# A change to a kernel

A Trainium2 kernel in raw Bass. Each change is traced through the code before it is run; then its result is given, and at the end why.

## The inputs

From the reference program:

~~~python
D_MODEL = 1024
BATCH = 1
SEQ = 256
DEPTH = 4
DEC_BATCH = 8
DEC_SEQ = 1
PAST_LEN = 2048
PAGE_SIZE = 128
N_MIXERS = 3
D_FF = 4 * D_MODEL
RMS_EPS = 1e-6
NEG_BIG = -1e30
GDN_HEADS = 8
GDN_DK = D_MODEL // GDN_HEADS
GDN_DV = D_MODEL // GDN_HEADS
GDN_KEY = GDN_HEADS * GDN_DK
GDN_VAL = GDN_HEADS * GDN_DV
GDN_CONV_CH = 2 * GDN_KEY + GDN_VAL
GDN_IN = GDN_CONV_CH + GDN_VAL + 2 * GDN_HEADS
CONV_W = 4
GDN_CHUNK = 64
ML_HEADS = 4
ML_DV = D_MODEL // ML_HEADS
ML_DK = ML_DV // 2
ML_IN = ML_HEADS * (2 * ML_DK + ML_DV) + D_MODEL + 2 * ML_HEADS
ML_CHUNK = 64
GATE_CAP = 15.0
RW_HEAD = 64
RW_HEADS = D_MODEL // RW_HEAD
RW_DECAY_LORA = 64
RW_A_LORA = 64
RW_GATE_LORA = 160
RW_GN_EPS = 64e-5
N_GDN_LAYERS = (DEPTH + 2) // 3
N_MLSTM_LAYERS = (DEPTH + 1) // 3
N_RWKV_LAYERS = DEPTH // 3
kernel_name = "hybrid_gdn_mlstm_rwkv7_decode_step"
~~~

The reference program's inputs, by name, type and shape:

~~~text
x_prompt: float32 [1, 256, 1024]
x_sample: float32 [8, 1, 1024]
state_gdn_conv: float32 [2, 8, 3, 3072]
state_gdn_S: float32 [2, 8, 8, 128, 128]
state_mlstm_C: float32 [1, 8, 4, 128, 256]
state_mlstm_n: float32 [1, 8, 4, 128]
state_mlstm_m: float32 [1, 8, 4]
state_rwkv_shift: float32 [1, 8, 1024]
state_rwkv_S: float32 [1, 8, 16, 64, 64]
norm_mix: float32 [4, 1024]
norm_ffn: float32 [4, 1024]
norm_final: float32 [1024]
gdn_w_in: float32 [2, 1024, 4112]
gdn_conv_w: float32 [2, 3072, 4]
gdn_a_log: float32 [2, 8]
gdn_dt_bias: float32 [2, 8]
gdn_norm_w: float32 [2, 128]
gdn_w_out: float32 [2, 1024, 1024]
ml_w_in: float32 [1, 1024, 3080]
ml_b_if: float32 [1, 8]
ml_norm_w: float32 [1, 1024]
ml_w_out: float32 [1, 1024, 1024]
rw_mu: float32 [1, 6, 1024]
rw_w_rkv: float32 [1, 3, 1024, 1024]
rw_w_o: float32 [1, 1024, 1024]
rw_w0: float32 [1, 1024]
rw_w1: float32 [1, 1024, 64]
rw_w2: float32 [1, 64, 1024]
rw_a0: float32 [1, 1024]
rw_a1: float32 [1, 1024, 64]
rw_a2: float32 [1, 64, 1024]
rw_g1: float32 [1, 1024, 160]
rw_g2: float32 [1, 160, 1024]
rw_k_k: float32 [1, 1024]
rw_k_a: float32 [1, 1024]
rw_r_k: float32 [1, 16, 64]
rw_lnx_w: float32 [1, 1024]
rw_lnx_b: float32 [1, 1024]
ffn_w1: float32 [4, 1024, 4096]
ffn_w2: float32 [4, 4096, 1024]
~~~

## The kernel

This version passes the check below. Parts that the changes do not touch are left out, as marked.

~~~python
import concourse.bass as bass
from concourse import mybir
from contextlib import ExitStack
import math
F32 = mybir.dt.float32
F32R = mybir.dt.float32r
ALU = mybir.AluOpType
ACT = mybir.ActivationFunctionType
AX = mybir.AxisListType
P = 128
D = 1024
KT = D // P
SEQ = 256
NS = 8
T = SEQ + NS
C = 128
FF = 4 * D
DEPTH = 4
GH = 8
MH = 4
RH = 16
UNIT = 256
UT = UNIT // P
RING = 5
LEVELS64 = 6
NEG = -1.0e30
GATE_CAP = 15.0
HD = 64
W_SCALE = math.exp(-0.5)
ML_SCALE = P ** -0.5
RMS_EPS = 1e-6
RW_GN_EPS = 64e-5
LN_DK = math.log(P)
RW_LN_SHIFT = 10.0 * math.log(2.0)
VEC_LOADS = 13
SPLITS = 4
# ... lines 37 to 42 stand in the diff
class Slots:
    def __init__(self, parts):
        self.parts = parts
    def __getitem__(self, at):
        return self.parts[at[1]][:, at[2]]
class Pair:
    def __init__(self, hi, lo):
        self.hi, self.lo = hi, lo
    def __getitem__(self, at):
        return (self.hi, self.lo)[at[2]]
class Counts:
    def __init__(self):
        self.waited, self.given, self.handed = {}, {}, {}
        self.tiles = self.units = self.parts = 0
    def seen(self, sem, n=1):
        self.waited[sem] = self.waited.get(sem, 0) + n
        return self.waited[sem]
    def up(self, sem, n=1):
        self.given[sem] = self.given.get(sem, 0) + n
        return n
    def own(self, sem):
        return self.given.get(sem, 0)
    def expect(self, sem, n=1):
        self.handed[sem] = self.handed.get(sem, 0) + n
        return self.handed[sem]
def flat(ap, n):
    names = "abcd"[:len(ap.shape)]
    v = ap.rearrange(" ".join(names) + " -> (" + " ".join(names) + ")")
    return v.rearrange("(r n) -> r n", n=n)
def hybrid_trunk(nc, a, o):
    ctx = ExitStack()
    with ctx:
# ... lines 75 to 79 left out
        hn = sb("hn", [P, KT, T])
# ... lines 81 to 86 left out
        ones = sb("ones", [P, P])
# ... lines 88 to 100 left out
        rstd = sb("rstd", [P, 2, T])
# ... lines 102 to 119 left out
        four_banks = ctx.enter_context(nc.psum_tensor("ps0", [P, 4 * 512], F32))
        ps = [four_banks[:, 512 * i:512 * (i + 1)] for i in range(4)]
# ... lines 122 to 126 left out
        S6 = {1: tri[:, 0], 2: tri[:, 2], 3: tri[:, 3],
              4: hn[:].rearrange("p k t -> p (k t)")[:, 0:D].rearrange("p (h v) -> p h v", h=GH)}
# ... lines 129 to 133 left out
        WT = hn[:].rearrange("p k t -> p (k t)")[:, 0:24 * HD].rearrange("p (c g h i) -> p c g h i", c=3, g=2, h=4)
        rsm = rstd[:].rearrange("p a t -> p (a t)")
# ... lines 136 to 158 left out
        ms_ev = semaphore("ms_ev")
# ... lines 160 to 165 left out
        sq_ok = semaphore("sq_ok")
# ... lines 167 to 184 left out
        rstd_ok = semaphore("rstd_ok")
# ... lines 186 to 212 left out
        x_upd = semaphore("x_upd")
# ... lines 214 to 272 left out
        ms_mm = semaphore("ms_mm")
# ... lines 274 to 302 left out
        x_T = semaphore("x_T")
# ... lines 304 to 334 left out
        vec_in = semaphore("vec_in")
# ... lines 336 to 354 left out
        qs_ok = semaphore("qs_ok")
# ... lines 356 to 376 left out
        ssq_ok = qs_ok
# ... lines 378 to 388 left out
        def A(i, n=1):
            return acts[:, 8 * i:8 * (i + n), :]
# ... lines 391 to 405 left out
        def rowbuf(i, nrow, ncol):
            return acts[0:nrow, 8 * i:, :].rearrange("p a b -> p (a b)")[:, 0:ncol]
# ... lines 408 to 413 left out
        trows = rowbuf(5, 96, 3 * P)
        swin = rowbuf(7, P, 24 * NS * 4).rearrange("p (n s j) -> p n s j", n=24, s=NS)
# ... lines 416 to 465 left out
        lo = [rt(T) for _ in range(2)]
# ... lines 467 to 482 left out
        MV = [rt(512).rearrange("p (s k) -> p s k", s=NS) for _ in range(2)]
# ... lines 484 to 490 left out
        shrow = rowbuf(2, 1 + NS, D)
# ... lines 492 to 500 left out
        mixer_lo = on("mixer_lo", [P, KT, T], "hn")
        MVM, krow_m, vrow_m = (nc.alloc_sbuf_tensor_at(n, [P, w], F32R, offset=place["tri"] + 4 * at)
                               for n, w, at in (("mvm", NS * 2 * P, 0), ("krow_m", P, 3520), ("vrow_m", 2 * P, 3648)))
        MVS = nc.alloc_sbuf_tensor_at("mvs", [P, 2, D], F32R, offset=place["hn"])
# ... lines 505 to 510 left out
        w_mout = Slots([on("w_mout0", [P, 2, KT, P], "hn"), on("w_mout1", [P, 2, KT, P], "acts", 3 * KT),
# ... lines 512 to 531 left out
        y_row = hn[:].rearrange("p k t -> p (k t)")[:, 0:2 * D].rearrange("p (t n) -> p t n", t=2)
        ys_row, g_row = vkf[0:NS, 0:D], vkf[:, D:2 * D]
        y_sq = trif[:, 0:24 * P]
        y_part = rstd[:, 0, 0:8].rearrange("p (t u) -> p t u", t=2)
        ys_part = rstd[0:NS, 0, 8:10]
        y_rs, ys_rs = rstd[:, 0, 10:12], rstd[0:NS, 0, 12:13]
# ... lines 538 to 585 left out
        for i in range(DEPTH):
# ... lines 587 to 591 left out
            elif i % 3 == 1:
# ... lines 593 to 606 left out
        for n, (copies, _) in enumerate(units):
            loads[n % RING] += len(copies)
            wloads.append(loads[n % RING])
        y_tile = made[lin_rdy] - KT
        def y_bank(n):
            return ps[(y_tile + n) % 8]
        Y_SMP = (3, 5)
        block = ctx.enter_context(nc.Block())
        def bc(ap, n, axis):
            shape = list(ap.shape)
            return ap.unsqueeze(axis).broadcast_to(shape[:axis] + [n] + shape[axis:])
        def four_times(ap):
            return bc(ap.rearrange("p (h n) -> p h n", h=4)[:, :, 0:NS], 4, 2)
        def bcl(h, n):
            return ident[0:n, h:h + 1].broadcast_to([n, P])
        def state_stores(i):
            return 16 * (0, GH, GH, GH + NP, 2 * GH + NP)[i + 1]
        def prompt_stores(i):
            return 16 * (i // 3 + 1) if i % 3 == 0 else 16 * (NS + MH + 3)
        @block.sync
        def _(sp):
# ... lines 628 to 633 stand in the diff
                        sp.wait_ge(su_ev, 3 + q)
                        sp.dma_start(o["rS_s"][0, :, 2 * q:2 * q + 2].rearrange("s h v k -> (h v) s k"), rS[:, q]).then_inc(
                            ss_out, 16)
                for j, first in enumerate(gdn_out):
                    if n == first + RING:
                        for i in range(GH):
                            h = OUTER[i][0]
                            sp.wait_ge(op_ev, 48 * j + 2 * i + 2)
                            sp.dma_start(o["gdn_S_s"][j, :, h].rearrange("s k v -> k s v"),
                                         st[:].rearrange("p (s h) d -> p h s d", h=GH)[:, h]).then_inc(ss_out, 16)
                if n >= RING:
                    used, value = units[n - RING][1]
                    sp.wait_ge(used, value)
# ... lines 647 to 652 stand in the diff
                sp.dma_start(o["y_p"][0, t * P:(t + 1) * P, :], y_row[:, t, :]).then_inc(y_out, 16)
            sp.wait_ge(yg_ok, 9)
            sp.dma_start(o["y_s"][:, 0, :], ys_row).then_inc(y_out, 16)
        @block.tensor
        def _(pe):
            count = Counts()
            last_read = {}
            def mm(out, lhsT, rhs, start=True, stop=True):
                return nc.tensor.matmul(out, lhsT, rhs, start=start, stop=stop)
            def tp(out, in_):
                n = in_.shape[0]
                return nc.tensor.transpose(out, in_, ident[0:n, 0:n])
            def norm(sq, summed=0, b=7):
                pe.wait_ge(*last_read[b])
                if summed:
                    pe.wait_ge(ssq_ok, count.seen(ssq_ok))
                    last = mm(ps[b][:, 0:T], ones[:], sq[:, 0, :], True, summed == KT)
                    count.seen(sq_ok, summed)
                for k in range(summed, KT):
                    pe.wait_ge(sq_ok, count.seen(sq_ok))
                    last = mm(ps[b][:, 0:T], ones[:], sq[:, k, :], k == 0, k == KT - 1)
                last.then_inc(ms_mm, count.up(ms_mm))
                last_read[b] = ms_ev, count.expect(ms_ev)
# ... lines 676 to 765 left out
            def low_product(tile, lo, k):
                out, w_hi, _ = tile
                return mm(out, w_hi[:, k, :], lo[:, k, :], False, k == KT - 1)
            def tile_done(last):
                last.then_inc(lin_rdy, count.up(lin_rdy))
                last_read[count.tiles % 8] = x_upd, count.expect(x_upd)
                count.parts += 1
                count.tiles += 1
            def split_out(hi, lo, begun):
                for _ in range(begun, KT):
# ... lines 776 to 842 left out
            def gdn(j):
# ... lines 844 to 851 left out
                def conv_states():
                    pe.wait_ge(crow_in, count.seen(crow_in, 16))
                    for h in range(2):
                        b = 4 + h
                        pe.wait_ge(*last_read[b])
                        for n in range(12):
                            last = tp(ps[b][:, 24 * n:24 * n + 24], rowbuf(5, 24, 3 * D)[:, (12 * h + n) * P:(12 * h + n + 1) * P])
# ... lines 859 to 880 left out
                def sum_squares():
# ... lines 882 to 889 left out
                    mm(ps[b][:, T:T + GH * NS], ones[:], qk_s).then_inc(sums_mm, count.up(sums_mm))
# ... lines 891 to 912 left out
                def decay_exponents():
# ... lines 914 to 923 left out
                    mm(ps[b][:, 64:96], ones[0:2 * GH, :], glm[0:2 * GH, :])
# ... lines 925 to 981 left out
                def sample_norm():
# ... lines 983 to 985 left out
                    mm(ps[b][:, 0:GH * NS], ones[:], E6[:, 0]).then_inc(on_mm, count.up(on_mm))
                    last_read[b] = on_ev, count.expect(on_ev)
                def outer_products(n, parts=(0, 1)):
                    h, _, *banks = OUTER[n]
# ... lines 990 to 1130 left out
            def mlstm(j):
# ... lines 1132 to 1151 left out
                def cumulate_forget():
# ... lines 1153 to 1157 left out
                    mm(ps[b][0:MH, C:SEQ], f[0], ones[:], True, False)
# ... lines 1159 to 1163 left out
                    mm(ps[b2][:, 4:8], ones[:], f[0], True, False)
# ... lines 1165 to 1178 left out
                def sample_rows():
# ... lines 1180 to 1182 left out
                    mm(ps[b][:, 0:64], ones[:], msm[:, 3:5].rearrange("p a b -> p (a b)"))
# ... lines 1184 to 1214 left out
                split_linear(mlstm_hi, mixer_lo, 3 * D, lambda n: mx_ev if n < RAW else ml_ev, hnl_ok, banks=4,
                             raw=(hn_split[:, 0], hn_split[:, 1]),
                             hooks={0.5: lambda: norm(hn, KT - 2), 0: sample_normalisers, 2.5: gates, 4: gates_to_columns, 5: cumulate_forget, 8.5: sample_gates, 8: sample_rows,
# ... lines 1218 to 1221 left out
                def sample_norm():
# ... lines 1223 to 1225 left out
                    sq = msm[:, 14:16].rearrange("p a (b s) -> p (a b) s", s=NS).rearrange("p (h r) s -> p h r s", r=2)
                    for r in range(2):
                        last = mm(ps[b][:, 0:MH * NS], ones[:], sq[:, :, r, :], r == 0, r == 1)
# ... lines 1229 to 1326 left out
            def rwkv(j):
# ... lines 1328 to 1374 left out
                for h in range(2):
                    b = h
                    pe.wait_ge(*last_read[b])
                    for k in range(4):
                        last = tp(ps[b][0:1 + NS, k * P:(k + 1) * P], hn[:, 4 * h + k, SEQ - 1:T])
# ... lines 1380 to 1420 left out
                def sum_key_squares(q0):
                    for q in range(q0, q0 + 4):
# ... lines 1423 to 1425 left out
                        mm(ps[b][:, 0:T], pair[:], hn[:, q, :]).then_inc(kk_mm, count.up(kk_mm))
# ... lines 1427 to 1515 left out
                def bonus(q, b):
# ... lines 1517 to 1519 left out
                    mm(ps[b][:, 0:T], pair[:], hn[:, q, :]).then_inc(gn3_mm, count.up(gn3_mm))
# ... lines 1521 to 1526 left out
                def first_fill(n):
# ... lines 1528 to 1530 left out
                    elif n < 18:
                        token_major((7, 5, 1)[(n - 12) // 2], 0, n % 2, b)
                    elif n < 22:
                        gram(5, 1, n - 18, b)
                    elif n < 28:
# ... lines 1536 to 1594 left out
                def chain_part(l, i):
# ... lines 1596 to 1604 left out
                    elif i == 1:
                        solved(0, c, 7)
                    elif i == 2:
# ... lines 1608 to 1665 left out
                for k in range(4, KT):
                    last = low_product(tile1, gdn_hi, k)
                tile_done(last)
                split_out(gout_hi, gdn_hi, 2)
            def shift_states():
                pe.wait_ge(shin_in, count.seen(shin_in, 16))
                b = 2
                pe.wait_ge(*last_read[b])
                for k in range(KT):
                    last = tp(ps[b][:, k * NS:(k + 1) * NS], shin[:, k * P:(k + 1) * P])
                last.then_inc(shT_mm, count.up(shT_mm))
                last_read[b] = shT_ev, count.expect(shT_ev)
            def final_rows(u):
                for n in (2 * u, 2 * u + 1):
                    pe.wait_ge(*last_read[(y_tile + n) % 8])
                    for t in range(2):
                        at = t * 2 * P + n % 2 * P
                        last = tp(y_bank(2 * u)[:, at:at + P], x[:, n, t * P:(t + 1) * P])
                last.then_inc(y_mm, count.up(y_mm))
                if u % 2:
# ... lines 1686 to 1692 stand in the diff
                for t in range(2):
# ... lines 1694 to 1708 stand in the diff
                             hooks={1: lambda: final_rows(0), 2: lambda: final_rows(1)} if i == DEPTH - 1 else {2: shift_states} if i == 1 else ())
            final_rows(2)
            final_rows(3)
        @block.scalar
        def _(ac):
            count = Counts()
            def act(out, in_, f, bias=0.0, scale=1.0):
                return nc.scalar.activation(out, in_, f, bias=bias, scale=scale)
            def exp_ln_table():
                nc.scalar.preload_act_table_set("natural_log_exp_and_others")
            def c(i, n=P):
                return cst[0:n, i:i + 1]
            def rsqrt(out, tmp, in_, eps, scale, evac, done, exp_bias=None, power=-0.5):
                act(tmp, in_, ACT.Ln, bias=eps, scale=scale).then_inc(evac, count.up(evac))
                ac.wait_ge(evac, count.own(evac))
                act(out, tmp, ACT.Exp, bias=exp_bias if exp_bias is not None else 0.0, scale=power).then_inc(
                    done, count.up(done))
            def norm(sq, i, early=0):
                if early:
                    gate_weights_hi(GH)
                for k in range(KT):
                    if i == 2 and k >= KT - 2:
                        for s in range(3 if k == KT - 2 else 1):
                            key_weights_hi(s if k == KT - 2 else 3)
                    if early and k == KT - 1:
                        ac.wait_ge(lin_rdy, count.tiles)
                        weight_hi()
                    ac.wait_ge(x_upd, count.seen(x_upd))
# ... lines 1737 to 1744 stand in the diff
                gate_weights_hi(MH)
                for k in range(KT):
                    if k == KT - 2:
                        for _ in range(LEAD):
                            weight_hi()
                    ac.wait_ge(x_upd, count.seen(x_upd))
                    act(hn_split[:, 0, k, :], x[:, k, :], ACT.Copy, scale=vec1[:, V_MIX + KT + k:V_MIX + KT + k + 1]).then_inc(
                        hnh_ok, count.up(hnh_ok))
                    act(hn[:, k, :], x[:, k, :], ACT.Square).then_inc(sq_ok, count.up(sq_ok))
                weight_hi()
                ac.wait_ge(ms_mm, count.seen(ms_mm))
                rsqrt(rstd[:, 1, :], rstd[:, 0, :], ps[7][:, 0:T], c(EPS), 1.0 / D, ms_ev, rstd_ok)
            def key_weights_hi(k):
                n = parts[count.parts][0]
                if k == 0:
                    for m in range(n, n + KT // UT):
                        ac.wait_ge(w_in[m % RING], 16 * wloads[m])
                act(w_key[k].rearrange("p (u n) -> p u n", u=KT // UT), ring[:, n % RING:n % RING + KT // UT, k, :],
                    ACT.Copy).then_inc(whi_ok, count.up(whi_ok))
                count.parts += 1
            def weight_hi():
                n, t, _, space = parts[count.parts]
                ac.wait_ge(w_in[n % RING], 16 * wloads[n])
                if count.parts >= SPLITS:
                    used, value = parts[count.parts - SPLITS][2]
                    ac.wait_ge(used, value)
                act(space[:, count.parts % SPLITS, 0], ring[:, n % RING, :, t * P:(t + 1) * P],
                    ACT.Copy).then_inc(whi_ok, count.up(whi_ok))
                count.parts += 1
# ... lines 1774 to 1776 left out
            def mixer_hi(hi, weights=()):
                for k in range(KT):
                    ac.wait_ge(hn_ok, count.seen(hn_ok))
                    act(hi[:, k, :], hn[:, k, :], ACT.Copy).then_inc(hnh_ok, count.up(hnh_ok))
                    if k in weights:
                        weight_hi()
            def row_squares(u):
                ac.wait_ge(y_mm, count.seen(y_mm))
                for t in range(2):
                    last = nc.scalar.activation(y_sq[:, 2 * P * (2 * u + t):2 * P * (2 * u + t + 1)], y_bank(2 * u)[:, t * 2 * P:(t + 1) * 2 * P], ACT.Square,
                                                accum_out=y_part[:, t, u:u + 1])
                last.then_inc(osqr_ok, count.up(osqr_ok))
                if u % 2:
                    ac.wait_ge(y_mm, count.seen(y_mm))
                    last = nc.scalar.activation(y_sq[0:NS, 16 * P + 4 * P * (u // 2):20 * P + 4 * P * (u // 2)], y_bank(Y_SMP[u // 2])[0:NS, :], ACT.Square,
                                                accum_out=ys_part[:, u // 2:u // 2 + 1])
                    last.then_inc(osqr_ok, count.up(osqr_ok))
            def out_projection(i):
                count.tiles += KT
                for k in range(KT):
                    if k < KT - 1:
                        if k == 4 and i == 1:
                            ac.wait_ge(sts_out, 16 * MH)
                        elif k == 4 and i != 2:
                            ac.wait_ge(ss_out, state_stores(i))
                        weight_hi()
# ... lines 1803 to 1805 left out
                    ac.wait_ge(x_upd, count.seen(x_upd))
                    act(hn_split[:, 0, k, :], x[:, k, :], ACT.Copy, scale=vec1[:, V_FFN + KT * i + k:V_FFN + KT * i + k + 1]).then_inc(
                        hnh_ok, count.up(hnh_ok))
                    act(A(7)[:, k, :], x[:, k, :], ACT.Square).then_inc(sq_ok, count.up(sq_ok))
            def mlp(i):
                for n in range(FF // P):
                    if n == 5:
                        exp_ln_table()
                        ac.wait_ge(ms_mm, count.seen(ms_mm))
                        rsqrt(rstd[:, 1, :], rstd[:, 0, :], ps[7][:, 0:T], c(EPS), 1.0 / D, ms_ev, rstd_ok, power=-1.0)
# ... lines 1816 to 1822 left out
                    act(h1_split[:, 0, n, :], relu[:, n % 4, :], ACT.Square).then_inc(h1h_ok, count.up(h1h_ok))
                    weight_hi()
                count.seen(h1_ok, 4)
                for n in range(FF // P - LEAD):
                    weight_hi()
                    if i == DEPTH - 1 and n in (17, 25):
                        row_squares(n // 8 - 2)
                count.tiles += KT
            def invert64(fill, x_, z_):
                def turned_half(h):
                    ac.wait_ge(Q_mm, count.seen(Q_mm))
                    act(z_[:, 8 * h:8 * h + 8, :], ps[4 + h][:].rearrange("p (m c) -> p m c", m=8), ACT.Copy).then_inc(
                        P_ev, count.up(P_ev))
                def new_half(dst, h):
                    ac.wait_ge(Q_mm, count.seen(Q_mm))
                    act(dst[:, 8 * h:8 * h + 8, :].rearrange("p (q a) c -> p a q c", a=2), bank_pair(h), ACT.Copy).then_inc(
                        P_ev, count.up(P_ev))
                for l in range(LEVELS64):
                    for h in range(2):
                        if l:
                            turned_half(h)
                        if (l, h) in fill:
                            fill[l, h]()
                    for h in range(2):
                        if l:
                            new_half(x_ if l < LEVELS64 - 1 else z_, h)
                        if (l, 2 + h) in fill:
# ... lines 1850 to 1857 stand in the diff
                def gate_logs():
                    ac.wait_ge(gp_in, count.seen(gp_in, 32))
                    act(gp[:, 2:3], gp[:, 0:1], ACT.Exp)
                    ac.wait_ge(gabs_ok, count.seen(gabs_ok))
                    gates = (slice(0, GH), slice(32, 32 + GH))
                    for r in gates:
                        last = act(rows[r, 0, 0:T], rows[r, 1, 0:T], ACT.Exp, scale=-1.0)
                    last.then_inc(ac_step, count.up(ac_step))
                    ac.wait_ge(ac_step, count.own(ac_step))
                    for r in gates:
                        last = act(rows[r, 0, 0:T], rows[r, 0, 0:T], ACT.Ln, bias=cst[r, ONE:ONE + 1])
                    last.then_inc(gln_ok, count.up(gln_ok))
                def silu_tile(n):
                    ac.wait_ge(taps_ok, count.seen(taps_ok))
                    to = rows_of(n // GH, n % GH)
                    act(to, stage[:, n % 4, :].rearrange("p (a b t) -> p a b t", a=2, b=2), ACT.Silu).then_inc(ac_step, count.up(ac_step))
                    if n < 16:
                        ac.wait_ge(ac_step, count.own(ac_step))
                        act(A(5, 2)[:, n, 0:SEQ].rearrange("p (a b t) -> p a b t", a=2, b=2), to, ACT.Square)
                ac.wait_ge(cw_in, 16 * (j + 1))
                for n in range(32):
# ... lines 1879 to 1888 left out
                    if n < 32 - LEAD:
                        weight_hi()
# ... lines 1891 to 1894 left out
                    if n == 19:
# ... lines 1896 to 1898 left out
                        act(A(5, 2)[:, 0:16, SEQ:T], acts[:, 0:16, SEQ:T], ACT.Square).then_inc(l2sq_ok, count.up(l2sq_ok))
                    if n == 26:
                        ac.wait_ge(sconv_ok, count.seen(sconv_ok))
                        act(acts[:, 16:24, SEQ:T], acts[:, 16:24, SEQ:T], ACT.Silu)
                        exp_ln_table()
# ... lines 1904 to 1919 left out
                exp_ln_table()
# ... lines 1921 to 1927 left out
                def sample_squares():
                    ac.wait_ge(ot_ev, count.seen(ot_ev))
                    act(E6[:, 0].rearrange("p (h s) -> p h s", h=GH), A(4)[:, :, SEQ:T], ACT.Square).then_inc(osq_ok, count.up(osq_ok))
# ... lines 1931 to 1940 left out
                def sample_norm():
                    ac.wait_ge(on_mm, count.seen(on_mm))
                    rsqrt(E6[:, 1], E6[:, 1], ps[6][:, 0:GH * NS], c(EPS), 1.0 / P, on_ev, on_ok)
# ... lines 1944 to 1959 left out
                def evacuate(c_):
                    ac.wait_ge(od_mm, count.seen(od_mm))
                    for hh in range(4):
                        cut = slice(hh * P, (hh + 1) * P)
                        last = nc.scalar.activation(osq(c_)[:, cut], ps[6 + c_ % 2][:, cut], ACT.Square, accum_out=oss(c_)[:, hh:hh + 1])
# ... lines 1965 to 1967 left out
                def output_norm(c_):
                    ac.wait_ge(ac_step, count.own(ac_step))
                    act(oss(c_), oss(c_), ACT.Ln, bias=c(EPS), scale=1.0 / P).then_inc(ac_step, count.up(ac_step))
# ... lines 1971 to 1976 left out
                weight_hi()
                solved_values(2)
                solved_values(3)
                weight_hi()
# ... lines 1981 to 1998 left out
                weight_hi()
                weight_hi()
                out_projection(3 * j)
            def mlstm(j):
# ... lines 2003 to 2012 left out
                def gate_logs():
                    exp_ln_table()
# ... lines 2015 to 2020 left out
                for n in range(RAW, 24):
# ... lines 2022 to 2032 left out
                    if n < 24 - LEAD:
                        weight_hi()
# ... lines 2035 to 2038 left out
                exp_ln_table()
# ... lines 2040 to 2054 left out
                def squares_of(h):
                    ac.wait_ge(mden_mm, count.seen(mden_mm))
                    for c in range(2):
                        last = nc.scalar.activation(ml_sq[:, c, :], ps[3 + c][:, 0:2 * P], ACT.Square,
# ... lines 2059 to 2078 left out
                rsqrt(msm[:, 18], msm[:, 18], ps[3][:, 0:MH * NS], c(EPS), 1.0 / (2 * P), on_ev, on_ok)
                for h in range(MH):
                    if h + 1 < MH:
                        weights_of(h + 1)
                    if h == 2:
                        weight_hi()
# ... lines 2085 to 2087 left out
                    if h == 2:
                        weight_hi()
# ... lines 2090 to 2095 left out
                weight_hi()
                weight_hi()
                out_projection(1)
            def rwkv(j):
# ... lines 2100 to 2123 left out
                exp_ln_table()
# ... lines 2125 to 2129 left out
                def key_squares(q0):
                    for q in range(q0, q0 + 4):
                        ac.wait_ge(kkr_ok, count.seen(kkr_ok))
                        act(hn[:, q, :], A(6)[:, q, :], ACT.Square).then_inc(kksq_ok, count.up(kksq_ok))
                def key_norms(q0):
                    for q in range(q0, q0 + 4):
                        ac.wait_ge(kk_act, count.seen(kk_act))
                        act(hn[:, q, :], hn[:, q, :], ACT.Ln, scale=2.0 ** 20).then_inc(ac_step, count.up(ac_step))
                        ac.wait_ge(ac_step, count.own(ac_step))
                        act(hn[:, q, :], hn[:, q, :], ACT.Exp, bias=c(RW_SHIFT), scale=-0.5).then_inc(
# ... lines 2140 to 2145 left out
                for n in range(KT):
# ... lines 2147 to 2159 left out
                    elif n in (0, 2):
# ... lines 2161 to 2163 left out
                        if n:
                            weight_hi()
                            weight_hi()
                    elif n in (3, 4):
                        key_norms(4 * n - 12)
                    elif n == 5:
                        states_to_keys(0)
                        weight_hi()
                for n in range(KT):
                    tile(7, n)
                    if n < KT - 3:
                        weight_hi()
                    if n == 0:
                        states_to_keys(4)
                    elif n == 1:
# ... lines 2179 to 2193 left out
                def first_fill(n):
# ... lines 2195 to 2198 left out
                    elif 22 <= n < 28:
# ... lines 2200 to 2227 left out
                def chain_part(l, i):
                    if i == 0:
                        new_sums(6)
                    elif i == 1:
                        solved(7)
                    elif i == 3:
# ... lines 2234 to 2237 left out
                def square(q):
                    ac.wait_ge(cent_mm, count.seen(cent_mm))
                    act(A(7)[:, q, :], ps[4 + q % 2][:, 0:T], ACT.Square).then_inc(gsq_ok, count.up(gsq_ok))
                def deviation(q):
                    ac.wait_ge(gn2_mm, count.seen(gn2_mm))
                    rsqrt(A(7)[:, q, :], A(7)[:, q, :], ps[6 + q % 2][:, 0:T], c(RW_EPS), 1.0 / HD, gn2_ev, grs_ok)
# ... lines 2244 to 2246 left out
                for c_ in range(4):
                    new_sums(0)
                    square(c_)
                    solved(1)
                    deviation(c_)
                    outputs(1, c_, 3)
                    if c_:
                        output_hi(c_ - 1)
                    weight_hi()
                for q in range(4, NP + 1):
                    if q < NP:
                        square(q)
                    if q == 4:
                        output_hi(3)
                    if q > 4:
                        deviation(q - 1)
                    if q == 5:
                        final_state(1, 2)
                for k in range(4, KT):
                    output_hi(k)
                out_projection(2)
                ac.wait_ge(rp_out, count.seen(rp_out, 16))
            at = 0
# ... lines 2270 to 2285 stand in the diff
                mlp(i)
            count.seen(x_upd, KT)
            row_squares(2)
            row_squares(3)
            ac.wait_ge(yg_ok, 5)
            rsqrt(y_rs, y_rs, y_rs, c(EPS), 1.0 / D, ms_ev, rstd_ok)
            ac.wait_ge(rstd_ok, count.own(rstd_ok))
            for t in range(2):
                part = y_row[:, t, 0:6 * P]
                act(part, part, ACT.Copy, scale=y_rs[:, t:t + 1]).then_inc(y_ev, count.up(y_ev))
            ac.wait_ge(yg_ok, 8)
            rsqrt(ys_rs, ys_rs, ys_rs, c(EPS, NS), 1.0 / D, ms_ev, rstd_ok)
        @block.vector
        def _(dv):
            count = Counts()
            def tt(out, in0, in1, op):
                return nc.vector.tensor_tensor(out, in0, in1, op)
            def ts(out, in0, s0, op0, s1=None, op1=None):
                if op1 is None:
                    return nc.vector.tensor_scalar(out, in0, s0, None, op0)
                return nc.vector.tensor_scalar(out, in0, s0, s1, op0, op1)
            def stt(out, in0, s, op0, in1, op1):
                return nc.vector.scalar_tensor_tensor(out=out, in0=in0, scalar=s, in1=in1, op0=op0, op1=op1)
# ... lines 2309 to 2314 stand in the diff
                    if hi is not None and k > 1:
                        mixer_lo_tile(hi, k - 2)
# ... lines 2317 to 2324 stand in the diff
                    mixer_lo_tile(hi, KT - 2)
                    mixer_lo_tile(hi, KT - 1)
                if first:
                    gate_weights_lo(GH)
            def scaled_residual_tile(n):
                count.tiles += 1
                dv.wait_ge(lin_rdy, count.tiles)
                tt(h1[:, n % 2, :], ps[(count.tiles - 1) % 8][:, 0:T], rstd[:, 1, :], ALU.mult).then_inc(dv_step, count.up(dv_step))
                dv.wait_ge(dv_step, count.own(dv_step))
                tt(x[:, n, :], x[:, n, :], h1[:, n % 2, :], ALU.add).then_inc(x_upd, count.up(x_upd))
            def residual_tile(n):
                count.tiles += 1
                dv.wait_ge(lin_rdy, count.tiles)
                tt(x[:, n, :], x[:, n, :], ps[(count.tiles - 1) % 8][:, 0:T], ALU.add).then_inc(x_upd, count.up(x_upd))
            def key_weights_lo(k):
                n = parts[count.parts][0]
                count.parts += 1
                dv.wait_ge(whi_ok, count.parts)
                four = slice(n % RING, n % RING + KT // UT)
                tt(ring_lo[:, four, k, :], ring[:, four, k, :], w_key[k].rearrange("p (u n) -> p u n", u=KT // UT),
                   ALU.subtract).then_inc(wlo_ok, count.up(wlo_ok))
            def weight_lo():
                n, t, _, space = parts[count.parts]
                count.parts += 1
                dv.wait_ge(whi_ok, count.parts)
                hi, lo = (space[:, (count.parts - 1) % SPLITS, i] for i in range(2))
                tt(lo, ring[:, n % RING, :, t * P:(t + 1) * P], hi, ALU.subtract).then_inc(
                    wlo_ok, count.up(wlo_ok))
# ... lines 2353 to 2355 left out
            def mixer_lo_tile(hi, k):
                dv.wait_ge(hnh_ok, count.seen(hnh_ok))
                tt(mixer_lo[:, k, :], hn[:, k, :], hi[:, k, :], ALU.subtract).then_inc(hnl_ok, count.up(hnl_ok))
# ... lines 2359 to 2376 left out
            def mlp(i):
# ... lines 2378 to 2388 left out
                for n in range(FF // P):
# ... lines 2390 to 2398 left out
                    if n % 8 >= 6:
                        if n == 6:
                            dv.wait_ge(rstd_ok, count.seen(rstd_ok))
# ... lines 2402 to 2446 left out
            def gdn(j):
# ... lines 2448 to 2575 left out
                def add_outer(n):
                    h, _, *banks = OUTER[n]
# ... lines 2578 to 2648 left out
            def mlstm(j):
# ... lines 2650 to 2655 left out
                def raw_tile(n):
                    dv.wait_ge(lin_rdy, count.tiles + n + 1)
                    tt(acts[:, n, :], ps[n % 4][:, 0:T], rstd[:, 1, :], ALU.mult).then_inc(mx_ev, count.up(mx_ev))
                norm(V_MIX + KT, mlstm_hi, after={4: lambda: (raw_tile(0), weight_lo())})
# ... lines 2660 to 2689 left out
                for _ in range(3):
# ... lines 2691 to 2693 left out
                for _ in range(2):
# ... lines 2695 to 2782 left out
                for _ in range(3):
# ... lines 2784 to 2870 left out
            def rwkv(j):
                xx = A(6)
                def mixed(into, m, k):
                    mu = vec1[:, V_MU + KT * m + k:V_MU + KT * m + k + 1]
                    stt(xj[into][:, k, :], xx[:, k, :], mu, ALU.mult, hn[:, k, :], ALU.add).then_inc(xj_ok, count.up(xj_ok))
# ... lines 2876 to 2878 left out
                dv.wait_ge(rstd_ok, count.seen(rstd_ok))
                dv.wait_ge(x_upd, count.own(x_upd))
                dv.wait_ge(shT_ev, count.own(shT_ev))
                for k in range(KT):
                    g = V_MIX + 2 * KT + k
                    stt(hn[:, k, :], x[:, k, :], vec1[:, g:g + 1], ALU.mult, rstd[:, 1, :], ALU.mult).then_inc(hn_ok, count.up(hn_ok))
# ... lines 2885 to 2889 left out
                    tt(xx[:, k, 1:SEQ], hn[:, k, 0:SEQ - 1], hn[:, k, 1:SEQ], ALU.subtract)
                    ts(xx[:, k, 0:1], hn[:, k, 0:1], -1.0, ALU.mult)
                    tt(xx[:, k, SEQ:T], shin_cols[:, k, :], hn[:, k, SEQ:T], ALU.subtract).then_inc(dv_step, count.up(dv_step))
# ... lines 2893 to 2895 left out
                for n, (m, into) in enumerate(((1, 1), (4, 0), (5, 1), (0, 0), (3, 1))):
                    if n == 2:
                        dv.wait_ge(lo_mm, 2)
                    elif n == 4:
# ... lines 2900 to 2918 left out
                def cap(q0):
                    for q in range(q0, q0 + 4):
                        dv.wait_ge(kk_mm, count.seen(kk_mm))
                        ts(hn[:, q, :], ps[KK_BANKS[q]][:, 0:T], 1e-24, ALU.max).then_inc(kk_act, count.up(kk_act))
                def keys(q0):
                    four = range(q0, q0 + 4)
                    for q in four:
                        dv.wait_ge(kkn_rs, count.seen(kkn_rs))
                        last = tt(A(6)[:, q, :], A(6)[:, q, :], hn[:, q, :], ALU.mult)
                    step(last)
                    for q in four:
                        last = ts(hn[:, q, :], A(5)[:, q, :], 1.0, ALU.subtract, vec2[:, V_KA + q:V_KA + q + 1], ALU.mult)
                    step(last)
                    for q in four:
                        stt(A(1)[:, q, :], hn[:, q, :], 1.0, ALU.add, A(1)[:, q, :], ALU.mult)
# ... lines 2934 to 2936 left out
                def bonus_products(q0):
                    dv.wait_ge(rk_ev, 3 * KT + q0 + 4)
                    for q in range(q0, q0 + 4):
                        last = stt(hn[:, q, :], A(0)[:, q, :], vec2[:, V_RK + q:V_RK + q + 1], ALU.mult, A(1)[:, q, :], ALU.mult)
# ... lines 2941 to 2996 left out
                for _ in range(3):
# ... lines 2998 to 3001 left out
                for h in range(2):
                    half = slice(h * HD, (h + 1) * HD)
                    first = ts(sa[half, 0].rearrange("p (n b) -> p n b", b=2), v[half, :, 0, :, h], -1.0, ALU.mult)
                    if not h:
                        first.then_inc(mrow_ok, count.up(mrow_ok))
# ... lines 3007 to 3035 left out
                def first_fill(n):
# ... lines 3037 to 3039 left out
                    elif 12 <= n < 18:
                        if n % 2:
                            token_major((RV, RB, RK)[(n - 12) // 2][0], b)
                    elif 18 <= n < 22:
                        gram(RBAB[1], n - 18, b)
                    elif 22 <= n < 28:
# ... lines 3046 to 3049 left out
                    elif 28 <= n < 32:
# ... lines 3051 to 3055 left out
                def bonus(q, b):
                    dv.wait_ge(gn3_mm, count.seen(gn3_mm))
                    tt(hn[:, q, :], ps[b][:, 0:T], A(7)[:, q, :], ALU.mult).then_inc(gn3_ev, count.up(gn3_ev))
                    dv.wait_ge(gn3_ev, count.own(gn3_ev))
                    stt(hn[:, q, :], hn[:, q, :], vec2[:, V_LNB + q:V_LNB + q + 1], ALU.add, A(3)[:, q, :], ALU.mult)
# ... lines 3061 to 3077 left out
                def group_norm(q):
                    dv.wait_ge(grs_ok, count.seen(grs_ok))
                    y = A(4)[:, q, :]
                    tt(y, ps[4 + q % 2][:, 0:T], A(7)[:, q, :], ALU.mult).then_inc(gn1_ev, count.up(gn1_ev))
                    dv.wait_ge(gn1_ev, count.own(gn1_ev))
                    step(tt(y, y, A(3)[:, q, :], ALU.mult))
                    tt(y, y, hn[:, q, :], ALU.add).then_inc(go_ok, count.up(go_ok))
                def output_lo(k):
                    dv.wait_ge(wt_ev, count.seen(wt_ev))
                    tt(gdn_hi[:, k, :], A(4)[:, k, :], gout_hi[:, k, :], ALU.subtract).then_inc(hnl_ok, count.up(hnl_ok))
                for c_ in range(4):
                    new_state(1, c_, 2)
                    group_norm(c_)
                    if c_:
                        output_lo(c_ - 1)
                    weight_lo()
                for q in range(4, NP):
                    group_norm(q)
                    if q == 4:
                        output_lo(3)
                for k in range(4, KT):
                    output_lo(k)
                count.tiles += 6 * KT
                residual(2)
# ... lines 3102 to 3114 stand in the diff
            dv.wait_ge(vec_T, count.seen(vec_T))
            copy(vec1[:], ps[0][:, 0:P])
            copy(vec2[:], ps[0][:, P:P + 58]).then_inc(vec_ok, count.up(vec_ok))
            dv.wait_ge(vec_ok, count.own(vec_ok))
            for i in range(DEPTH):
                if i == 3:
                    for _ in range(EARLY):
                        weight_lo()
                    gate_weights_lo(GH)
                if i % 3 == 0:
                    norm(V_MIX + KT * i, (gdn_hi, mlstm_hi)[i % 3], i == 0)
                (gdn, mlstm, rwkv)[i % 3](i // 3)
                mlp(i)
            final_gain(2)
            dv.wait_ge(y_mm, count.seen(y_mm))
            dv.wait_ge(osqr_ok, count.seen(osqr_ok))
            nc.vector.tensor_reduce(y_rs, y_part, AX.X, ALU.add).then_inc(yg_ok, 1)
            dv.wait_ge(rstd_ok, count.seen(rstd_ok))
            for t in range(2):
                stt(y_row[:, t, 6 * P:D], y_bank(6)[:, t * 2 * P:(t + 1) * 2 * P], y_rs[:, t:t + 1], ALU.mult,
                    g_row[:, 6 * P:D], ALU.mult).then_inc(yg_ok, 1)
# ... lines 3136 to 3138 left out
            dv.wait_ge(rstd_ok, count.seen(rstd_ok))
# ... lines 3140 to 3143 left out
        def _(po):
# ... lines 3145 to 3159 left out
            gp_.memset(ones[:], 1.0).then_inc(consts, count.up(consts))
# ... lines 3161 to 3266 left out
            def sum_squares(sq, n):
                po.wait_ge(sq_ok, count.seen(sq_ok))
                for k in range(1, n):
                    po.wait_ge(sq_ok, count.seen(sq_ok))
                    if k > 1:
                        po.wait_ge(po_step, count.own(po_step))
                    last = gp_.tensor_tensor(sq[:, 0, :], sq[:, 0, :], sq[:, k, :], ALU.add)
                    if k < n - 1:
                        last.then_inc(po_step, count.up(po_step))
                last.then_inc(ssq_ok, count.up(ssq_ok))
                count.seen(sq_ok, KT - n)
            def load_gdn(i):
                j = i // 3
                if i:
                    po.wait_ge(x_upd, 16 * i)
# ... lines 3282 to 3288 left out
                if i:
                    sum_squares(hn, KT - 2)
                    po.wait_ge(x_upd, 16 * i + KT)
                    po.wait_ge(ss_out, state_stores(i - 1))
                load(rowbuf(5, 24, 3 * D), a["state_gdn_conv"][j].rearrange("b t c -> (b t) c"), crow_in)
# ... lines 3294 to 3308 left out
            def load_mlstm(i):
                po.wait_ge(x_upd, 16 * i)
# ... lines 3311 to 3318 left out
                sum_squares(hn, KT - 2)
                po.wait_ge(x_upd, 16 * i + KT)
# ... lines 3321 to 3349 left out
            def load_rwkv(i):
                po.wait_ge(x_upd, 16 * i)
                load(shin, a["state_rwkv_shift"][0], shin_in)
                sum_squares(hn, KT - 2)
                po.wait_ge(x_upd, 16 * i + KT)
# ... lines 3355 to 3357 left out
            count.seen(sq_ok, KT)
# ... lines 3359 to 3364 left out
            po.wait_ge(x_upd, 16 * DEPTH - KT)
# ... lines 3366 to 3372 left out
_INS = ['x_prompt', 'x_sample', 'state_gdn_conv', 'state_gdn_S', 'state_mlstm_C', 'state_mlstm_n', 'state_mlstm_m',
        'state_rwkv_shift', 'state_rwkv_S', 'norm_mix', 'norm_ffn', 'norm_final', 'gdn_w_in', 'gdn_conv_w', 'gdn_a_log',
        'gdn_dt_bias', 'gdn_norm_w', 'gdn_w_out', 'ml_w_in', 'ml_b_if', 'ml_norm_w', 'ml_w_out', 'rw_mu', 'rw_w_rkv',
        'rw_w_o', 'rw_w0', 'rw_w1', 'rw_w2', 'rw_a0', 'rw_a1', 'rw_a2', 'rw_g1', 'rw_g2', 'rw_k_k', 'rw_k_a', 'rw_r_k',
        'rw_lnx_w', 'rw_lnx_b', 'ffn_w1', 'ffn_w2']
# ... lines 3378 to 3385 left out
def kernel(**inputs):
# ... lines 3387 to 3400 left out
    return tuple(r.results[0][f"out_{name}_dram"] for name, _ in _OUTS)
~~~

## The check

Each version is built for the chip and then run in the instruction-level simulator with its race detector on. The run must end, and the outputs must be finite and agree with the reference within bounds. A version can fail by a data race, a semaphore race, a deadlock, NaN or inf, wrong values, a read of memory that it has not written, or a refusal by the build. The simulator fills memory that was never written with NaN and refuses most reads of bytes that still belong to an earlier tile.

## Change 1, to the kernel above

~~~diff
--- before.py
+++ after.py
@@ -37,6 +37,7 @@
 LEAD = 3
 EARLY = 2
 RAW = 4
+SUMMED = 5
 V_MIX, V_FFN, V_FINAL, V_ML, V_MU = 0, 32, 64, 72, 80
 V_W0, V_A0, V_KK, V_KA, V_RK, V_LNW, V_LNB, V_GN = 0, 8, 16, 24, 32, 40, 48, 56
 ONE, EPS, QSCALE, RW_SHIFT, RW_EPS, ZERO = range(6)
@@ -628,6 +629,12 @@
             for t in range(2):
                 sp.dma_start(rowbuf(1 + t, P, D), a["x_prompt"][0, t * P:(t + 1) * P, :]).then_inc(x_in, 16)
             sp.dma_start(rowbuf(3, NS, D), a["x_sample"][:, 0, :]).then_inc(x_in, 16)
+            def small_vectors():
+                at = 0
+                for name, n in (("rw_w0", 8), ("rw_a0", 8), ("rw_k_k", 8), ("rw_k_a", 8), ("rw_r_k", 8), ("rw_lnx_w", 8),
+                                ("rw_lnx_b", 8), ("gdn_norm_w", 2)):
+                    sp.dma_start(rowbuf(0, 58, 2 * P)[:, P:][at:at + n, :], flat(a[name], P)).then_inc(vec_in, 16)
+                    at += n
             for n, (copies, _) in enumerate(units):
                 if n == last_back + RING:
                     for q in range(NP):
@@ -647,6 +654,8 @@
                 for copy in copies:
                     dst, src = copy(ring[:, n % RING])
                     sp.dma_start(dst, src).then_inc(w_in[n % RING], 16)
+                if n == 0:
+                    small_vectors()
             for t in range(2):
                 sp.wait_ge(y_ev, t + 1)
                 sp.wait_ge(yg_ok, 6 + t)
@@ -1686,7 +1695,21 @@
                     for m in range(2 * u - 2, 2 * u + 2):
                         last = tp(y_bank(Y_SMP[u // 2])[0:NS, m % 4 * P:(m % 4 + 1) * P], x[:, m, SEQ:T])
                     last.then_inc(y_mm, count.up(y_mm))
+            def first_norm(sq):
+                b = 1
+                pe.wait_ge(*last_read[b])
+                count.seen(sq_ok, SUMMED)
+                for k in range(SUMMED, KT):
+                    pe.wait_ge(sq_ok, count.seen(sq_ok))
+                    if k == KT - 1:
+                        pe.wait_ge(ssq_ok, count.seen(ssq_ok))
+                        mm(ps[b][:, 0:T], ones[:], sq[:, 0, :], False, False)
+                    last = mm(ps[b][:, 0:T], ones[:], sq[:, k, :], k == SUMMED, k == KT - 1)
+                last.then_inc(ms_mm, count.up(ms_mm))
+                last_read[b] = ms_ev, count.expect(ms_ev)
             pe.wait_ge(consts, count.seen(consts))
+            for _ in range(8):
+                mm(ps[7][:, 0:P], ones[:], ones[:])
             pe.wait_ge(x_in, count.seen(x_in, 48))
             for k in range(KT):
                 b = k
@@ -1694,15 +1717,18 @@
                     tp(ps[b][:, t * P:(t + 1) * P], rowbuf(1 + t, P, D)[:, k * P:(k + 1) * P])
                 tp(ps[b][:, SEQ:T], rowbuf(3, NS, D)[:, k * P:(k + 1) * P]).then_inc(x_T, count.up(x_T))
                 last_read[b] = x_upd, count.expect(x_upd)
+            first_norm(A(7))
             pe.wait_ge(vec_in, count.seen(vec_in, 16 * VEC_LOADS))
             b = 0
             pe.wait_ge(*last_read[b])
             tp(ps[b][:, 0:P], rowbuf(0, P, P))
             tp(ps[b][:, P:P + 58], rowbuf(0, 58, 2 * P)[:, P:]).then_inc(vec_T, count.up(vec_T))
             last_read[b] = vec_ok, count.expect(vec_ok)
+            for _ in range(6):
+                mm(ps[7][:, 0:T], ones[:], A(7)[:, 1, :])
             for i in range(DEPTH):
-                if i != 1:
-                    norm(hn if i else A(7), KT - 2, 1)
+                if i > 1:
+                    norm(hn, KT - 2, 1)
                 (gdn, mlstm, rwkv)[i % 3](i // 3)
                 split_linear(hn_split[:, 0], hn_split[:, 1], FF, relu_ev, hnl_ok, hooks={1: lambda: norm(A(7), KT)})
                 split_linear(h1_split[:, 0], h1_split[:, 1], D, x_upd, h1_ok, kch=4,
@@ -1737,8 +1763,15 @@
                     act(sq[:, k, :], x[:, k, :], ACT.Square).then_inc(sq_ok, count.up(sq_ok))
                 for _ in range(1, early):
                     weight_hi()
-                if not i:
-                    exp_ln_table()
+                ac.wait_ge(ms_mm, count.seen(ms_mm))
+                rsqrt(rstd[:, 1, :], rstd[:, 0, :], ps[1][:, 0:T], c(EPS), 1.0 / D, ms_ev, rstd_ok)
+            def first_norm(sq):
+                exp_ln_table()
+                count.seen(x_upd, KT)
+                for k in range(KT):
+                    ac.wait_ge(x_T, count.seen(x_T))
+                    act(sq[:, k, :], ps[k][:, 0:T], ACT.Square).then_inc(sq_ok, count.up(sq_ok))
+                weight_hi()
                 ac.wait_ge(ms_mm, count.seen(ms_mm))
                 rsqrt(rstd[:, 1, :], rstd[:, 0, :], ps[1][:, 0:T], c(EPS), 1.0 / D, ms_ev, rstd_ok)
             def raw_entry():
@@ -1850,8 +1883,7 @@
                             fill[l, 2 + h]()
             def gdn(j):
                 if not j:
-                    for _ in range(EARLY):
-                        weight_hi()
+                    weight_hi()
                 mixer_hi(gdn_hi, (KT // 2,))
                 if not j:
                     gate_weights_hi(GH)
@@ -2270,16 +2302,13 @@
             for w, n in ((a["norm_mix"], 32), (a["norm_ffn"], 32), (a["norm_final"], 8), (a["ml_norm_w"], 8), (a["rw_mu"], 48)):
                 ac.dma_start(rowbuf(0, P, P)[at:at + n, :], flat(w, P)).then_inc(vec_in, 16)
                 at += n
-            at = 0
-            for name, n in (("rw_w0", 8), ("rw_a0", 8), ("rw_k_k", 8), ("rw_k_a", 8), ("rw_r_k", 8), ("rw_lnx_w", 8),
-                            ("rw_lnx_b", 8), ("gdn_norm_w", 2)):
-                ac.dma_start(rowbuf(0, 58, 2 * P)[:, P:][at:at + n, :], flat(a[name], P)).then_inc(vec_in, 16)
-                at += n
             for i in range(DEPTH):
-                if i == 1:
+                if i == 0:
+                    first_norm(A(7))
+                elif i == 1:
                     raw_entry()
                 else:
-                    norm(hn if i else A(7), i, (0, 0, 0, EARLY)[i])
+                    norm(hn, i, (0, 0, 0, EARLY)[i])
                 if i % 3 == 2:
                     count.seen(hn_ok, KT)
                 (gdn, mlstm, rwkv)[i % 3](i // 3)
@@ -2309,6 +2338,8 @@
             def copy(out, in_):
                 return nc.vector.tensor_copy(out, in_)
             def norm(g, hi=None, first=False, after={}):
+                if first:
+                    weight_lo()
                 dv.wait_ge(rstd_ok, count.seen(rstd_ok))
                 dv.wait_ge(x_upd, count.own(x_upd))
                 for k in range(KT):
@@ -2317,8 +2348,7 @@
                     stt(hn[:, k, :], x[:, k, :], vec1[:, g + k:g + k + 1], ALU.mult, rstd[:, 1, :], ALU.mult).then_inc(
                         hn_ok, count.up(hn_ok))
                     if first and k == 1:
-                        for _ in range(EARLY):
-                            weight_lo()
+                        weight_lo()
                     if k in after:
                         after[k]()
                 if hi is not None:
@@ -3102,13 +3132,13 @@
             for k in range(KT):
                 dv.wait_ge(x_T, count.seen(x_T))
                 copy(x[:, k, :], ps[k][:, 0:T]).then_inc(x_upd, count.up(x_upd))
-                if 2 <= k < KT - 1:
+                if 2 <= k <= SUMMED:
                     sums = A(7)[:, 0, :]
                     dv.wait_ge(sq_ok, k)
                     if k > 2:
                         dv.wait_ge(dv_step, count.own(dv_step))
                     last = tt(sums, sums, A(7)[:, k - 1, :], ALU.add)
-                    if k < KT - 2:
+                    if k < SUMMED:
                         last.then_inc(dv_step, count.up(dv_step))
                     else:
                         last.then_inc(ssq_ok, count.up(ssq_ok))
~~~

### Trace

1. The hunks in order.
   - A constant `SUMMED = 5` is added.
   - The eight small-vector loads move from the ACT queue to SP after unit 0. They write `rowbuf(0, 58, 2 * P)` and raise `vec_in`.
   - PE gains `first_norm` (bank 1; waits `sq_ok`, `ssq_ok`; raises `ms_mm`), eight products `ones x ones` into `ps[7][:, 0:P]`, and six products into `ps[7][:, 0:T]`. Its `norm` call is now guarded by `i > 1`.
   - ACT gains `first_norm`, which squares straight from `ps[k]` after `x_T` instead of from `x` after `x_upd`. One early `weight_hi` moves there and one stays in `gdn`.
   - DVE's `norm` splits the early `weight_lo` calls in two.
   - DVE's running sum on `A(7)[:, 0, :]` ends at k = 5 instead of 6.

2. Small vectors. Their column counts sum to 8·7 + 2 = 58, and the destination slices are unchanged. ACT still issues 5 loads and SP issues 8, so 13 increments of 16 meet `vec_in, 16 * VEC_LOADS` with `VEC_LOADS = 13`. PE waits only for the full total, so two issuing queues leave no ambiguous intermediate value. SP reaches the loads after unit 0, for which `n >= RING` is false, so no consumer is needed first. This closes.

3. The sum of squares on DVE. At k = 2 it waits `sq_ok >= 2` and adds column 1. At k = 3 it adds column 2, and at k = 4 column 3. At k = 5 it waits `sq_ok >= 5`, adds column 4 and raises `ssq_ok`. Column 0 then holds squares 0 to 4, which is five terms. `dv_step` is raised at k = 2, 3, 4 and waited at k = 3, 4, 5. PE adds columns 5, 6 and 7 itself, so all eight squares are counted once.

4. Accumulation order in PE's `first_norm`. At k = 5 the product has start true. At k = 6 it has neither flag. At k = 7 the sum goes in with start false, then column 7 with stop true. The bank is opened by the first product issued there, so the group is sound.
   Could bank 1 still be read when k = 5 is issued? `last_read[1]` is `x_upd, 2`, the DVE copy of `ps[1]`. The product also waits `sq_ok >= 6`, which follows ACT's square of `ps[1]`. Both readers are covered.

5. Progress. ACT's squares wait only `x_T`, which PE raises after its transposes. DVE's copies wait `x_T`, and its adds wait ACT. PE's `first_norm` waits both. ACT then does `weight_hi`, which needs SP's unit 0, and waits `ms_mm`. No cycle appears. ACT keeps its counters right with `count.seen(x_upd, KT)`.

6. Early weights. ACT raises `whi_ok` to 1 in `first_norm` and to 2 at the start of `gdn`, before `mixer_hi`. DVE's first `weight_lo` waits 1 before `rstd_ok`, and the second, at k == 1, waits 2. ACT's second `weight_hi` does not wait on `hn_ok`, so DVE is not held by itself. The total of two matches `EARLY`.

7. Operands. The eight opening products read `ones`, which is written before the `consts` increment waited just above. Bank 7 has no earlier user, and the transpose into `ps[7]` follows on the same PE queue. The Trainium skill (PSUM page) states that matmuls complete in program order. The warm-up contents are overwritten before any read. This closes.

8. Vector transposes into bank 0. PE waits `last_read[0]`, which is `x_upd, 1`, the DVE copy. ACT's square of `ps[0]` was covered by `sq_ok`, waited up to 8 in `first_norm`. Both readers have finished.

9. The six later products, `mm(ps[7][:, 0:T], ones[:], A(7)[:, 1, :])`. The moving operand was written by ACT's square 1, covered by `sq_ok`. Who reads bank 7 before this write?
   - ACT's square of `ps[7]` raises `sq_ok` to 8, which PE waited for.
   - DVE's `copy(x[:, 7, :], ps[7][:, 0:T])` raises `x_upd` to 8. `last_read[7]` holds exactly `x_upd, 8`, but the loop does not wait for it.

10. Does some other wait order that copy indirectly? Before the six products PE has waited the following.
    - `consts` and `x_in`: neither comes from DVE.
    - `x_upd >= 2` (bank 1) and `x_upd >= 1` (bank 0): copies 1 and 0 only.
    - `sq_ok >= 8`: ACT's squares wait `x_T`, not `x_upd`, since this change removed that link.
    - `ssq_ok >= 1`: raised by DVE at k = 5, before the copies at k = 6 and k = 7.
    - `vec_in`: raised by DMAs, none of which waits for DVE in the printed lines.
    So copy 7 has no path to the PE write. It may read `ones x square` results in place of the transposed tile, and the two accesses are to the same bytes of bank 7. With vectors already loaded, PE can go from the last square to these products while DVE is still finishing adds and copies.

11. A second exposure is in the same area. ACT's `act(sq[:, k, :], ps[k][:, 0:T], ACT.Square)` and DVE's `copy(x[:, k, :], ps[k][:, 0:T])` both start at `x_T >= k + 1`, and nothing separates them. The Trainium skill (PSUM page) says ScalarE and VectorE reading one bank and quadrant at the same time raise a collision, reads against reads included. Whether the detector reports two reads is not shown, so this ranks below step 10.

12. The rest. The filler results are never read, and the next real write to bank 7 comes from PE itself in order. `rstd_ok`, `ms_ev` and the bank 1 read by `rsqrt` keep their old pairing through `ms_mm`. `vec_ok` is untouched.

13. Weighing. The counts, sums and progress hold. The missing order between DVE's copy of `ps[7]` and PE's six products into `ps[7]` exists on every schedule as an unordered pair. The shared reads of each bank by ACT and DVE are a further conflict of the same class. The forecast is a data race on PSUM, met during the opening of the kernel, with the chance of a pass left to a detector that looks only at actual overlap.

Verdict before the run: it fails with a data race (chance of passing: 12 in 100).

### Result

The version failed with a data race.

~~~text
PsumBankConflict: PSUM bank conflict (core 0): Activation READ(ps0) and the earlier DVE READ(ps0) both use PSUM bank 0, partitions 0-31, and nothing orders them: the earlier instruction is DVE instruction #1 and engine Activation is only synchronized with DVE instructions through #0.
Prior Instruction I-19112 : DVE TensorCopy wait:S[x_T]>=1 out=[dt.float32@x_set:[[2112, 128], [1, 264]]] in=[dt.float32@ps0_set:[[2048, 128], [1, 264]]]  update:S[x_upd]++1
Current Instruction I-15647 : ACT Activation wait:S[x_T]>=1 out=[dt.float32@acts_set+14784:[[16896, 128], [1, 264]]] in=[dt.float32@ps0_set:[[2048, 128], [1, 264]], 0, 1, 0] func=ActivationFunctionType.Square  update:S[sq_ok]++1
~~~

## Trying a fix

Step 11 found this. ACT I-15647, the square of ps[0], and DVE I-19112, copy #1, both wait only x_T >= 1. Each pair needs an order; making ACT wait x_upd also orders copy 7 before the six filler products of step 10.

~~~diff
--- before.py
+++ after.py
@@ -1768,7 +1768,6 @@
             def first_norm(sq):
                 exp_ln_table()
-                count.seen(x_upd, KT)
                 for k in range(KT):
-                    ac.wait_ge(x_T, count.seen(x_T))
+                    ac.wait_ge(x_upd, count.seen(x_upd))
                     act(sq[:, k, :], ps[k][:, 0:T], ACT.Square).then_inc(sq_ok, count.up(sq_ok))
                 weight_hi()
~~~

Square k now follows copy k, and PE's wait for sq_ok >= 8 carries copy 7 to the filler products. ACT still counts eight x_upd. No cycle arises: DVE at k = 5 needs sq_ok 5, which needs only x_upd 5. The remaining risk is the earlier weight_hi, whose space is in left-out lines and could likely only matter if it overlaps startup rows. Chance of passing: 85 in 100.

The patched version passed the check.

The run confirms that the patched version passes the check; it was not run on a chip. The patch cures the fault: each square now follows DVE's copy of its tile, and through `sq_ok` the copy of tile 7 precedes PE's six products. It gives up the overlap of a tile's square with its copy but keeps the squares reading PSUM. The forecast's remark on the space of `weight_hi` was a guess at left-out lines.

## Why change 1 failed

The rule that decides is in the Trainium skill's PSUM page: two engines on one bank and quadrant need an order, reads against reads included. Before the change ACT waited `x_upd` and squared `x[:, k, :]`, so DVE alone read these banks. On a chip, overlapping reads, which the shared `x_T` trigger makes likely, raise `PSUM_COLLISION` and mostly return wrong data, by that page's measurements.

The trace in hindsight. The forecast of a failure was right, but it put the wrong pair first: steps 9, 10 and 13 rest on DVE's copy of `ps[7]` against PE's later products, while the run stopped at the shared reads that step 11 ranked second. Step 11's doubt, "Whether the detector reports two reads is not shown", is settled: it does. Step 13's allowance for a detector that looks only at overlap is answered by "nothing orders them".

The bank 7 gap is genuine by the printed code, though no run reported it. The patched version closes it with the same wait: ACT's square of tile 7 waits `x_upd` 8, and PE waits `sq_ok` 8 before those products. Steps 9, 10 and 11 hold.

To carry over. When a change lets ScalarE read a PSUM bank directly that VectorE also reads or writes in the same quadrant, check that something orders the two accesses, and that waits which relied on the old chain through the copy's semaphore still cover later writes to the bank.
